# Conditioned layer: adaptive norm, mLSTM and HGRN heads, gated convolutional feed-forward

A Trainium2 kernel in Tile, and a series of changes to it. Each change is traced through the code, then its result is given.

`K.run` traces one layer in three phases: `start` normalises the input and begins the input projection, `mixer` runs the mLSTM and HGRN heads as generators beside the remaining projections, and `tail` finishes the output projection and does the remaining norms and the feed-forward. Weights stream on `nc.sync` into `raw` tiles, ScalarE rounds them into `whi`, VectorE forms the remainder in `wlo`, and TensorE accumulates three products per block into PSUM tiles of tags `mm` and `sd`. The conditioning matrix `w_ada` streams on the same queue in 192 pieces, four to an entry; `ada_step` issues a piece's matmuls into a PSUM tile of tag `ad`, or of tag `sd` for odd entries until `h` is full, and `ada_finish` empties an entry. Deferred work sits in `bg`, which `tick` advances one step at a time and `settle` empties. Tile places all semaphores from the order in which the code reads and writes tiles, and a tile's slot is free again only after its last reader.

## The inputs

The reference program's inputs, by name, type and shape:

~~~text
x_prompt: float32 [1, 256, 2048]
x_sample: float32 [8, 4, 2048]
state_mlstm_C: float32 [1, 8, 4, 128, 256]
state_mlstm_n: float32 [1, 8, 4, 128]
state_mlstm_m: float32 [1, 8, 4]
state_hgrn_S: float32 [1, 8, 8, 128, 128]
cache_ffn_conv: float32 [1, 8, 2, 5504]
c_prompt: float32 [1, 2048]
c_sample: float32 [8, 2048]
hgrn_lb_logits: float32 [2, 1024]
w_ada: float32 [1, 2048, 12288]
b_ada: float32 [1, 12288]
w_in: float32 [1, 2048, 7176]
b_gate_a: float32 [1, 2, 4]
norm_a: float32 [1, 1024]
norm_b: float32 [1, 1024]
w_out: float32 [1, 2048, 2048]
ln1_g: float32 [1, 2048]
ln1_b: float32 [1, 2048]
w_up: float32 [1, 2048, 11008]
conv_w: float32 [1, 3, 5504]
conv_b: float32 [1, 5504]
w_down: float32 [1, 5504, 2048]
ln2_g: float32 [1, 2048]
ln2_b: float32 [1, 2048]
~~~

## The kernel

This version passes the check below. Parts that the changes do not touch are left out, as marked.

~~~python
from contextlib import ExitStack
import numpy as np
import concourse.bacc as bacc
import concourse.bass as bass
import concourse.tile as tile
from concourse import mybir
from concourse.bass_utils import run_bass_kernel_spmd
F32 = mybir.dt.float32
F32R = mybir.dt.float32r
U8 = mybir.dt.uint8
AF = mybir.ActivationFunctionType
ALU = mybir.AluOpType
PSUM = bass.MemoryType.PSUM
P = 128
D = 2048
KT = 16
TP = 256
NB = 8
TS = 4
T = TP + NB * TS
SP0 = T - P
HA, HB = 4, 8
DVA = 256
DFF = 5504
NF = DFF // P
EPS = 1e-5
ALPHA = 2.0 ** 0.25
BIG = 3.0e38
GK = 8
NT = 72
NL = 3
NH = 4
NR = 4
NA = 3
NPRE = 12
WIDTH = 3
SPACING = 5
KG = (2, 2, 4, 4, 4)
NSPLIT = 28
NUP = 3
LEVELS = (1, 2, 4, 8, 16, 32, 64)
CHUNKS = (15, 14, 14)
PK = {}
_o = 0
for _n, _w in (("b_ada", 96), ("norm_a", 8), ("norm_b", 8), ("ln1_g", 16), ("ln1_b", 16), ("ln2_g", 16),
               ("ln2_b", 16), ("conv_w", 3 * NF), ("conv_b", NF), ("lb", 16)):
    PK[_n] = (_o, _o + _w)
    _o += _w
NPK = _o
CC = {}
# ... lines 51 to 54 left out
NCC = _o
def _constants():
    c = np.zeros((P, NCC), np.float32)
    def put(name, a):
        c[: a.shape[0], CC[name][0]:CC[name][1]] = a
# ... lines 60 to 70 left out
    put("i4", np.tile(np.eye(32, dtype=np.float32), (4, 1)))
    put("ii4", np.tile(np.eye(32, 9, dtype=np.float32), (4, 1)))
# ... lines 73 to 76 left out
    rows[:, 1] = np.where(first, -BIG, 0.0)
    lm = np.zeros((P, len(LEVELS), T // 2), np.float32)
    for i, m in enumerate(LEVELS):
        def pair(s, u):
            return (s // (2 * m) == u // (2 * m)) & (s % (2 * m) < m)
        r = p[p % (2 * m) >= m]
        lm[:, i, :P] = np.tile(pair(p[:, None], r[None, :]), (1, 2))
# ... lines 84 to 87 left out
WIN_ORDER = []
for _g in range(4):
    WIN_ORDER += [("a", _g), ("b", 2 * _g), ("b", 2 * _g + 1)]
Y_ORDER = [k for kind, h in WIN_ORDER for k in ((2 * h, 2 * h + 1) if kind == "a" else (8 + h,))]
O_QA, O_KA, O_VA, O_IA, O_FA, O_OA, O_FB, O_QB, O_VB, O_GB = (
    0, 512, 1024, 2048, 2052, 2056, 3080, 4104, 5128, 6152)
def head_cols(kind, h):
    if kind == "a":
        return [O_QA + h * P, O_KA + h * P, O_VA + h * DVA, O_VA + h * DVA + P, O_OA + h * DVA, O_OA + h * DVA + P]
    return [O_FB + h * P, O_QB + h * P, O_VB + h * P, O_GB + h * P]
class K:
    def __init__(self, ctx, tc, i, o):
        self.ctx, self.tc, self.nc, self.i, self.o = ctx, tc, tc.nc, i, o
        self.n = 0
    def nm(self, s):
        self.n += 1
        return f"{s}_{self.n}"
    def tt(self, out, a, b, op, eng=None):
        (eng or self.nc.vector).tensor_tensor(out=out, in0=a, in1=b, op=op)
    def stt(self, out, a, s, b, op0, op1):
        self.nc.vector.scalar_tensor_tensor(out=out, in0=a, scalar=s, in1=b, op0=op0, op1=op1)
    def tsc(self, out, a, s1, s2, op0, op1=None, eng=None):
        kw = {} if op1 is None else {"op1": op1}
        (eng or self.nc.vector).tensor_scalar(out=out, in0=a, scalar1=s1, scalar2=s2, op0=op0, **kw)
    def act(self, out, a, f, **kw):
        self.nc.scalar.activation(out, a, f, **kw)
    def mm(self, out, lhsT, rhs, start, stop, **kw):
        self.nc.tensor.matmul(out, lhsT, rhs, start=start, stop=stop, **kw)
    def ps(self, w, tag="sd"):
        return self.psum.tile([P, w], F32, tag=tag, name=self.nm(tag), bufs={"mm": 2, "ad": 1, "sd": 5}[tag])
    def t288(self, dt=F32):
        return self.misc.tile([P, T], dt, tag="t", name=self.nm("t"), bufs=NT)
    def pk(self, name, j, n=1):
        a = PK[name][0] + j
        return self.pks[:, a:a + n]
    def cst(self, name, rows=P):
        a, b = CC[name]
        return self.cs[:rows, a:b]
    def split(self, src, hi=None, lo=None):
        hi = self.t288(F32R) if hi is None else hi
        lo = self.t288(F32R) if lo is None else lo
        self.nc.scalar.copy(hi, src)
        self.tt(lo, src, hi.bitcast(F32), ALU.subtract)
        return hi, lo
    def queue_weights(self):
        i, q = self.i, []
        for g, ks in enumerate(KG):
            if g == len(KG) - 1:
                q.append(i["w_gate"])
            q += [i[f"w_in_a{g}"][p] for p in range(NSPLIT * ks // GK)]
# ... lines 138 to 140 left out
        q += [i["w_out_b"][z, p] for z in range(2) for p in range(KT // 2)]
        q += [i["w_up_a"][g, p] for g in range(4) for p in range(NUP)]
        j = 0
        for c, nk in enumerate(CHUNKS):
            for n in range(2 * max(j, NUP), 2 * (j + nk)):
                q += [i["w_up_b"][n - 2 * NUP][:, z * GK:(z + 1) * GK] for z in range(2)]
            j += nk
            for n in range(KT):
                q += [i[f"w_down{c}"][n][:, :GK], i[f"w_down{c}"][n][:, GK:]]
        self.wq = q
        self.w_raw, self.w_hi, self.w_lo, self.w_used = [], [], [], 0
    def load_to(self, n):
        while len(self.w_raw) < min(n, len(self.wq)):
            src = self.wq[len(self.w_raw)]
            raw = self.wp.tile([P, 1024], F32, tag="raw", name=self.nm("raw"), bufs=NR)
            w = int(np.prod(src.shape[1:]))
            self.nc.sync.dma_start(raw[:, :w], src.rearrange("p a c -> p (a c)") if len(src.shape) == 3
                                   else src.rearrange("p a b c -> p (a b c)"))
            self.w_raw.append((raw, w))
    def high_to(self, n):
        while len(self.w_hi) < min(n, len(self.wq)):
            self.load_to(len(self.w_hi) + 1)
            raw, w = self.w_raw[len(self.w_hi)]
            hi = self.wp.tile([P, 1024], F32R, tag="whi", name=self.nm("whi"), bufs=NH)
            self.nc.scalar.copy(hi[:, :w], raw[:, :w])
            self.w_hi.append(hi)
    def low_to(self, n):
        while len(self.w_lo) < min(n, len(self.wq)):
            self.high_to(len(self.w_lo) + 1)
            (raw, w), hi = self.w_raw[len(self.w_lo)], self.w_hi[len(self.w_lo)]
            lo = self.wp.tile([P, 1024], F32R, tag="wlo", name=self.nm("wlo"), bufs=NL)
            self.tt(lo[:, :w], raw[:, :w], hi[:, :w].bitcast(F32), ALU.subtract)
            self.w_lo.append(lo)
    def granule(self):
        n = self.w_used
        self.w_used += 1
        self.low_to(n + NL - 1)
        self.high_to(n + NH - 1)
        self.load_to(n + NL + NR - 1)
        return self.w_hi[n], self.w_lo[n]
    def products(self, ps, hl, c0, xs, first, last, w=P):
        hi, lo = hl
        for q, (xh, xl) in enumerate(xs):
            c = slice(c0 + q * w, c0 + (q + 1) * w)
            self.mm(ps, hi[:, c], xh, first and q == 0, False)
            self.mm(ps, hi[:, c], xl, False, False)
            self.mm(ps, lo[:, c], xh, False, last and q == len(xs) - 1)
    def project(self, xs):
        ps = self.ps(T, "mm")
        for k in range(0, len(xs), GK):
            part = xs[k:k + GK]
            self.products(ps, self.granule(), 0, part, k == 0, k + GK >= len(xs))
            self.slot()
        return ps
    def tick(self):
        for g in list(self.bg):
            if next(g, self) is self:
                self.bg.remove(g)
    def slot(self):
        self.tick()
        self.credit += self.rate
        while self.credit >= 1.0:
            self.credit -= 1.0
            self.ada_step()
        self.since += 1
        for g in list(self.active):
            if next(g, self) is self:
                self.active.remove(g)
    def later(self, *fs):
        def run():
            for f in fs:
                f()
                yield
        self.bg.append(run())
    def settle(self):
        while self.bg:
            self.tick()
    def ada_load(self, n):
        while len(self.ad_raw) < min(n, len(self.ad_order) * 4):
            s = len(self.ad_raw)
            ahead = 0 <= s - 8 * 20 < NPRE
            if not ahead and s >= (self.ad_n if s < 8 * 20 else max(self.ad_n, 8 * 20 + NPRE)) + NA:
                break
            if ahead:
                raw = self.pre.tile([P, 4, 256], F32, tag="apre", name=self.nm("apre"), bufs=NPRE)
            else:
                raw = self.wp.tile([P, 4, 256], F32, tag="araw", name=self.nm("araw"), bufs=NA)
            blk, z = self.ad_order[s // 4]
            self.nc.sync.dma_start(raw, self.i["w_ada"][blk, z, s % 4])
            self.ad_raw.append(raw)
    def ada_step(self):
        s = self.ad_n
        if s >= self.ad_stop:
            return
        self.ad_n += 1
        self.ada_load(s + NA)
        raw = self.ad_raw[s]
        g = s % 4
        if g == 0:
            if self.ad_pend is not None and self.ad_pend[0]:
                next(self.ad_pend[1])
            self.ad_ps = self.ps(256, "sd" if s // 4 % 2 and len(self.h) < KT else "ad")
        for q in range(4):
            self.mm(self.ad_ps[32 * q:32 * q + 32], self.csp[:, 4 * g + q, :], raw[:, q, :], g == 0, g == 3)
        if g == 3:
            self.ad_pend = [True, None]
            self.ad_pend[1] = self.ada_finish(*self.ad_order[s // 4], self.ad_ps, self.ad_pend)
            self.bg.append(self.ad_pend[1])
    def ada_finish(self, blk, z, ps, pend):
        sb = self.misc.tile([P, 256], F32, tag="adsb", name=self.nm("adsb"), bufs=2)
# ... lines 251 to 266 left out
    def mp(self, which, n):
        return self.mod[:, 16 * which + n, 0:1]
    def ms(self, which, n):
        return self.mod[:, 16 * which + n, 1:9].unsqueeze(2).to_broadcast([P, NB, TS])
    @staticmethod
    def smp(ap):
        return ap[:, TP:T].rearrange("p (b t) -> p b t", t=TS)
    def rstd_of(self, v, pool=False):
        r, q = self.t288(), self.t288()
        self.act(r, v, AF.Ln)
        self.act(r, r, AF.Exp, scale=-0.5)
        if pool:
            eng = self.nc.gpsimd
            self.tt(q, r, v, ALU.mult, eng=eng)
            self.tt(q, q, r, ALU.mult, eng=eng)
            self.tsc(q, q, -0.5, 1.5, ALU.mult, ALU.add, eng=eng)
            self.tt(r, r, q, ALU.mult, eng=eng)
            return r
        self.tt(q, r, v, ALU.mult)
        self.stt(q, q, -0.5, r, ALU.mult, ALU.mult)
        self.stt(r, q, 1.5, r, ALU.add, ALU.mult)
        return r
    def colsum(self, ps, t, k, n):
        j = 32 * (k % 4)
        self.mm(ps[j:j + 32], self.ones[:, :32], t, k < 4, k >= n - 4)
    def total(self, ps):
        sb = self.t288()
        self.nc.scalar.copy(sb, ps)
        out = self.ps(T)
        self.mm(out, self.ones, sb, True, True)
        return out
    def log1pexp(self, src):
        e = self.t288()
        self.act(e, src, AF.Abs)
        self.act(e, e, AF.Exp, scale=-1.0)
        self.act(e, e, AF.Ln, bias=1.0)
        return e
    def run(self):
        nc, tc, ctx, i = self.nc, self.tc, self.ctx, self.i
        self.misc = ctx.enter_context(tc.tile_pool(name="misc", bufs=1))
        self.wp = ctx.enter_context(tc.tile_pool(name="wp", bufs=1))
        self.psum = ctx.enter_context(tc.tile_pool(name="psum", bufs=1, space=PSUM))
# ... lines 309 to 312 left out
        self.csp = one([P, KT, 32], F32, name="csp")
        self.lm = one([P, len(LEVELS), T // 2], U8, name="lm")
        self.ones = one([P, P], F32, name="ones")
        nc.gpsimd.memset(self.ones, 1.0)
        self.eps = one([P, 1], F32, name="eps")
        nc.gpsimd.memset(self.eps, EPS)
        nc.scalar.preload_act_table_set("natural_log_exp_and_others")
        self.queue_weights()
        self.active, self.bg, self.since, self.credit, self.rate = [], [], 99, 0.0, 0.0
        self.ad_order = [(b, z) for k in range(4) for z in range(2) for b in (k, 4 + k)]
        self.ad_order += [(b, z) for b in range(8, 24) for z in range(2)]
        self.ad_raw, self.ad_n, self.ad_pend, self.h = [], 0, None, []
        self.ad_stop = 8 * 20 - 4
        self.start()
        self.mixer()
        self.tail()
    def start(self):
        nc, i = self.nc, self.i
        ct = self.t288()[:, :KT * 9].rearrange("p (k c) -> p k c", c=9)
        nc.sync.dma_start(ct, i["ct"])
        xs = self.xs = [self.t288() for _ in range(KT)]
        for k in range(KT):
            nc.sync.dma_start(xs[k], i["xt"][:, k, :])
        self.ada_load(NA)
        a, b = CC["cap"][0], PK["b_ada"][1]
        nc.sync.dma_start(self.cs[:, :a], i["cst"][:, :a])
# ... lines 339 to 343 left out
        self.act(e, e, AF.Ln, bias=1.0)
        self.stt(e, ct, 0.0, e, ALU.min, ALU.subtract)
        self.act(e, e, AF.Exp)
        self.tt(self.csp[:, :, 0:9], ct, e, ALU.mult)
# ... lines 348 to 351 left out
        self.tsc(mu, self.total(sm), 1.0 / (32 * D), None, ALU.mult)
        self.ada_step()
        self.ada_step()
        sq = self.ps(T)
        for k in range(KT):
            self.tt(xs[k], xs[k], mu, ALU.subtract, eng=nc.gpsimd if k % 3 == 2 else None)
            s = self.t288()
            if k % 4 == 3:
                self.tt(s, xs[k], xs[k], ALU.mult)
            else:
                self.act(s, xs[k], AF.Square)
            self.colsum(sq, s, k, KT)
            if k % 4 == 1:
                self.ada_step()
        var = self.t288()
        self.tsc(var, self.total(sq), 1.0 / (32 * D), EPS, ALU.mult, ALU.add)
# ... lines 368 to 371 left out
        for _ in range(2):
            self.tick()
            self.ada_step()
        k0, done = 0, 0
        for g, ks in enumerate(KG[:-1]):
            while len(self.h) < k0 + ks:
                self.tick()
            nj = GK // ks
            for p in range(NSPLIT // nj):
                hl = self.granule()
                for j in range(nj):
                    ps = self.ps(T, "sd" if j % 2 else "mm")
                    self.products(ps, hl, j * ks * P, self.h[k0:k0 + ks], True, True)
                    self.tick()
                    self.bg.append(self.partial(self.z[nj * p + j], ps, g == 0))
                for _ in range(2 if done < 13 or done % 3 == 0 else 1):
                    self.ada_step()
                done += 1
            k0 += ks
        while len(self.h) < KT:
            self.tick()
    def partial(self, a, ps, first):
        if first:
            self.nc.scalar.copy(a, ps)
        else:
            self.tt(a, a, ps, ALU.add)
        yield
    def hidden(self, k):
        x = self.xs[k]
        hf = self.t288()
        self.tt(x, x, self.rx, ALU.mult)
        self.tsc(hf[:, :TP], x[:, :TP], self.mp(1, k), self.mp(0, k), ALU.mult, ALU.add)
        self.tt(self.smp(hf), self.smp(x), self.ms(1, k), ALU.mult)
        self.tt(self.smp(hf), self.smp(hf), self.ms(0, k), ALU.add)
        yield
        self.h.append(self.split(hf))
    def mixer(self):
        nc, i = self.nc, self.i
        self.y = [None] * KT
        with self.tc.tile_pool(name="side", bufs=1) as side:
            self.side = side
            self.qm = []
            for j in range(2):
                t = side.tile([P, NB, 32], F32, name=f"qm{j}")
# ... lines 416 to 421 left out
            lmf = side.tile([P, len(LEVELS), T // 2], F32, tag="km", name="lmf", bufs=1)
# ... lines 423 to 430 left out
            todo = []
            pend = [(kh, len(head_cols(*kh))) for kh in WIN_ORDER]
            have = []
            def ready(t):
                have.append(t)
                kh, n = pend[0]
                if len(have) == n:
                    todo.append((self.mlstm if kh[0] == "a" else self.hgrn, kh[1], list(have)))
                    have.clear()
                    pend.pop(0)
            def feed():
                if todo and g not in self.active and len(self.active) < WIDTH and self.since >= SPACING:
                    f, h, zs = todo.pop(0)
                    self.active.append(f(h, zs))
                    self.since = 0
            for p in range(NSPLIT // 2):
                hl = self.granule()
                for j in range(2):
                    ps = self.ps(T, "mm")
                    self.products(ps, hl, j * 512, self.h[12:], True, True)
                    self.tick()
                    self.later(lambda a=self.z[2 * p + j], ps=ps: (self.tt(a, a, ps, ALU.add), ready(a)))
                feed()
                self.slot()
            self.rate = 1.2
            slot = self.slot
            def fed():
                feed()
                slot()
            self.slot = fed
            for n in range(56 - NSPLIT):
                ps = self.project(self.h)
                a = self.t288()
                self.later(lambda a=a, ps=ps: (nc.scalar.copy(a, ps), ready(a)))
            self.r = []
            for n in range(KT):
# ... lines 467 to 470 left out
                nc.scalar.mul(x, x, ALPHA)
                self.later(lambda x=x, ps=ps, n=n: self.gated(x, ps, 2, n))
            self.bg.append(self.constants())
            for p in range(KT // 2):
                hl = self.granule()
                for j in range(2):
                    ps = self.ps(T, "mm")
                    self.products(ps, hl, j * 512, [self.y[k] for k in Y_ORDER[8:12]], True, True)
                    self.tick()
                    self.later(lambda n=2 * p + j, ps=ps: self.gated(self.r[n], ps, 2, n))
                self.slot()
            while todo or self.active:
                self.slot()
            self.settle()
            self.slot = slot
    def hgrn_lb(self):
        side = self.side
        self.lb = side.tile([P, HB], F32, name="lb")
        self.lb1 = side.tile([P, HB], F32, name="lb1")
        m = side.tile([P, HB], F32, name="lbm")
        e = side.tile([P, 2 * HB], F32, name="lbe")
        self.tt(m, self.pk("lb", 0, HB), self.pk("lb", HB, HB), ALU.max)
        for q in range(2):
            self.tt(e[:, q * HB:(q + 1) * HB], self.pk("lb", q * HB, HB), m, ALU.subtract)
# ... lines 495 to 499 left out
    def gates(self, ps):
        nc, i, side = self.nc, self.i, self.side
        H = HA
        row = lambda: self.t288()[:H]
        bg = side.tile([64, 1], F32, name="bg")
        nc.gpsimd.dma_start(bg, i["bg"])
        m0 = side.tile([H, NB], F32, name="m0")
# ... lines 507 to 510 left out
        rp = side.tile([P, T + 72], F32, name="rp")
        self.rp = rp
        nc.gpsimd.memset(rp, 0.0)
        self.em = side.tile([P, T], F32, name="em")
# ... lines 515 to 551 left out
        mo = side.tile([H, 1 + NB], F32, name="mo")
# ... lines 553 to 563 left out
        self.gt = side.tile([P, 5, H], F32, name="gt")
        nc.vector.tensor_copy(self.gt, tp.rearrange("p (a b) -> p a b", b=H))
    def to_token_major(self, src, bank):
        for q, t0 in enumerate((0, P, SP0)):
            self.nc.tensor.transpose(bank[:, q * P:(q + 1) * P], src[:, t0:t0 + P], self.cst("ident"))
    def diagonal(self):
        qm = self.qm[self.nq % len(self.qm)]
        self.nq += 1
        qd = qm.rearrange("p b t -> p (b t)")
        return qm, bass.AP(tensor=qd.tensor, offset=qd.offset, ap=[qd.ap[0], [32 + TS, NB], [1, TS]])
    def carried(self, qm, st, w):
        cp = self.ps(w)
        for b in range(NB):
            j = 32 * (b % 4)
            self.mm(cp[j:j + 32], qm[:, b, :], st[:, b, :], b < 4, b >= 4)
        return cp
    def triple(self):
        return self.side.tile([P, 3, 32], F32, tag="tri", name=self.nm("tri"), bufs=5)
    @staticmethod
    def x3(ap):
        return ap.unsqueeze(1).to_broadcast([P, 3, 32])
    def stack(self, out, src):
        self.nc.tensor.transpose(out[:96], src.rearrange("p a b -> p (a b)"), self.cst("ident"))
    def stacked(self, tp, part):
        t = self.side.tile([96, P], F32R, tag="stk", name=self.nm("stk"), bufs=6)
        self.nc.scalar.copy(t, tp[:96])
        r = slice(32 * part, 32 * part + 32)
        self.tt(t[r], tp[r], t[r].bitcast(F32), ALU.subtract)
        return t
    def masked(self, t):
        vm = self.side.tile([96, NB, P], F32R, tag="km", name=self.nm("vm"), bufs=1)
        self.tt(vm, t.bitcast(F32).unsqueeze(1).to_broadcast([96, NB, P]),
                self.cst("bm3", 96).unsqueeze(2).to_broadcast([96, NB, P]), ALU.mult, eng=self.nc.gpsimd)
        return vm
    def outer(self, k3, vm, x):
        u = self.ps(512)
        self.mm(u, k3, vm[:, 4 * x:4 * x + 4, :], True, True)
        return u
    def update(self, st, decay, u, x):
        for b in range(4 * x, 4 * x + 4):
            self.stt(st(b), st(b), decay(b), u[:, (b % 4) * P:(b % 4 + 1) * P], ALU.mult, ALU.add)
    def mlstm(self, h, z):
        nc, side = self.nc, self.side
        q, k, v0, v1, o0, o1 = z
        SC = float(P) ** -0.5
        c0 = side.tile([P, NB, DVA + 1], F32, tag="c0", name=self.nm("c0"), bufs=1)
        nc.sync.dma_start(c0, self.i["c0"][h])
        vs = side.tile([P, 3, DVA + 1], F32, tag="vsa", name=self.nm("vs"), bufs=1)
# ... lines 612 to 625 left out
        dm = side.tile([P, 416], F32, tag="s416", name=self.nm("dm"), bufs=4)
# ... lines 627 to 631 left out
        sc = side.tile([P, NB], F32, tag="sc", name=self.nm("sc"), bufs=2)
# ... lines 633 to 646 left out
        kw = side.tile([P, 2, P], F32, tag="kw", name=self.nm("kw"), bufs=2)
# ... lines 648 to 657 left out
        ci = side.tile([P, DVA + 1], F32, tag="cia", name=self.nm("ci"), bufs=1)
# ... lines 659 to 669 left out
        def attend(lhs, lci):
            o = self.ps(T)
            self.mm(o[:, 0:TP], lhs(0), s[:, 0:TP], True, False)
            self.mm(o[:, P:TP], lhs(1), s[:, TP:384], False, False)
            self.mm(o[:, TP:T], lhs(2), s[:, 384:416], False, False)
            self.mm(o[:, TP:T], lci, self.cst("i4"), False, True)
            return o
        den = attend(lambda a: self.ones, ci[:, DVA:DVA + 1].to_broadcast([P, P]))
        yield
        co = side.tile([P, DVA + 1], F32, tag="co", name=self.nm("co"), bufs=1)
# ... lines 680 to 716 left out
        na = side.tile([P, 2 * NB], F32, tag="na", name=self.nm("na"), bufs=2)
# ... lines 718 to 736 left out
    def hgrn(self, h, z):
# ... lines 738 to 742 left out
        c, k = self.t288(), self.t288()
        self.stt(c, f, 0.0, lse, ALU.min, ALU.subtract)
        self.stt(k, f, 0.0, lse, ALU.max, ALU.add)
        self.act(c, c, AF.Exp)
        self.act(k, k, AF.Exp, scale=-1.0)
# ... lines 748 to 752 left out
        def v4(ap, m):
            w = T if m < TS else TP
            return ap[:, :w].rearrange("p (n z m) -> p n z m", z=2, m=m)
        xs = {}
        def decays(m):
            x = xs[m] = self.t288()
            c4, x4 = v4(c, m), v4(x, m)
            self.act(x4[:, :, 1, :], c4[:, :, 1, :], AF.Exp)
            if m == 1:
                nc.gpsimd.tensor_copy(x4[:, :, 0, :], v4(k, m)[:, :, 0, :])
            else:
                end = c4[:, :, 0, m - 1:m].to_broadcast(list(c4[:, :, 0, :].shape))
                self.tt(x4[:, :, 0, :], end, c4[:, :, 0, :], ALU.subtract)
                self.act(x4[:, :, 0, :], x4[:, :, 0, :], AF.Exp)
        def weigh(m):
            x4, c4 = v4(xs[m], m), v4(c, m)
            end = c4[:, :, 0, m - 1:m].to_broadcast(list(c4[:, :, 0, :].shape))
            self.tt(c4[:, :, 1, :], c4[:, :, 1, :], end, ALU.add)
            self.tt(x4[:, :, 1, :], x4[:, :, 1, :], v4(q, m)[:, :, 1, :], ALU.mult)
            if m > 1:
                self.tt(x4[:, :, 0, :], x4[:, :, 0, :], v4(k, m)[:, :, 0, :], ALU.mult, eng=nc.gpsimd)
        def scores(m):
            x = xs.pop(m)
            if m == P:
                p = self.ps(P)
                self.mm(p, x[:, :P], x[:, P:TP], True, True)
                return p
            w = (T if m < TS else TP) // 2
            p = self.ps(w)
            x4 = v4(x, m)
# ... lines 783 to 788 left out
        def select(m, p):
            as3 = lambda ap: ap.rearrange("p (n m) -> p n m", m=m)
            w = (T if m < TS else TP) // 2
            nc.vector.copy_predicated(v4(a, m)[:, :, 1, :], as3(self.lm[:, LEVELS.index(m), :w]), as3(p))
        vs = side.tile([P, 3, P], F32, tag="vs", name=self.nm("vs"), bufs=WIDTH)
# ... lines 794 to 798 left out
        a = side.tile([P, 416], F32, tag="s416", name=self.nm("a"), bufs=4)
# ... lines 800 to 809 left out
        eb = side.tile([P, 2, NB, TS], F32, tag="eb", name=self.nm("eb"), bufs=WIDTH)
# ... lines 811 to 813 left out
        s0 = side.tile([P, NB, P], F32, tag="s0", name=self.nm("s0"), bufs=2)
# ... lines 815 to 835 left out
        ci = side.tile([P, P], F32, tag="ci", name=self.nm("ci"), bufs=WIDTH)
# ... lines 837 to 853 left out
        yield
        st = lambda b: s0[:, b, :]
        dc = lambda b: eb[:, 0, b, TS - 1:TS]
        select(32, p)
        weigh(P)
# ... lines 859 to 871 left out
        nc.scalar.copy(a[:, T:T + P], p)
        self.stt(lg, g, 0.0, lg, ALU.min, ALU.subtract)
        self.act(lg, lg, AF.Exp)
        kt = self.ps(TP)
# ... lines 876 to 878 left out
        kwt = side.tile([P, 2, P], F32, tag="kw", name=self.nm("kwt"), bufs=2)
# ... lines 880 to 893 left out
        self.mm(sn, kwt[:, 1, :], vs[:, 1, :], False, True)
        yield
        so = side.tile([P, P], F32, tag="so", name=self.nm("so"), bufs=1)
        nc.scalar.copy(so, sn)
        nc.gpsimd.dma_start(self.o["sp"][h], so)
        ss = self.ps(T)
        self.mm(ss, self.ones, sq, True, True)
        yield
        var = self.t288()
        self.tsc(var, ss, 1.0 / P, EPS, ALU.mult, ALU.add)
        rs = self.rstd_of(var, pool=True)
        yield
        yield
        y = self.t288()
        self.stt(y, of, self.pk("norm_b", h), rs, ALU.mult, ALU.mult)
        self.tt(y, y, lg, ALU.mult)
        self.y[8 + h] = self.split(y)
    def gated(self, r, src, which, n):
        self.stt(r[:, :TP], src[:, :TP], self.mp(which, n), r[:, :TP], ALU.mult, ALU.add)
        t = self.side_t()
        self.tt(t, self.smp(src), self.ms(which, n), ALU.mult)
        self.tt(self.smp(r), self.smp(r), t, ALU.add)
    def side_t(self):
        return self.misc.tile([P, NB, TS], F32, tag="gt", name=self.nm("gt"), bufs=3)
    def moments(self, ws, wq, st):
        nc, r = self.nc, self.r
        pv = self.ps(T)
        for n in range(4):
            while st["ready"] <= n:
                yield
            self.colsum(pv, r[n], n, 4)
        yield
        sb = self.t288()
        nc.scalar.copy(sb, pv)
        yield
        p = self.ps(T)
        self.mm(p, self.ones, sb, True, True)
        yield
        piv = self.t288()
        nc.scalar.mul(piv, p, 1.0 / (32 * 4 * P))
        yield
        s1, s2 = st["sums"] = self.ps(T), self.ps(T)
        squared, centred, k, done = [], 0, 0, 0
        while done < KT:
            for n, s in squared:
                q = slice(32 * (n % 4), 32 * (n % 4) + 32)
                self.mm(s1[q], ws(n), r[n], n < 4, n >= KT - 4)
                self.mm(s2[q], wq(n), s, n < 4, n >= KT - 4)
                done += 1
            squared = []
            while k < min(centred, st["ready"]) and len(squared) < 2:
                s = self.t288()
                self.act(s, r[k], AF.Square)
                squared.append((k, s))
                k += 1
            for eng in (nc.vector, nc.gpsimd):
                if centred < KT:
                    self.tt(r[centred], r[centred], piv, ALU.subtract, eng=eng)
                    centred += 1
            yield
    def closing(self, n, ps, which, st):
        self.gated(self.r[n], ps, which, n)
        yield
        st["ready"] = n + 1
    def pick(self, src, w=None, tag="sd"):
        p = self.ps(T, tag)
        w = self.cst("i4")[:, 0:1] if w is None else w
        self.mm(p, w.to_broadcast([P, P]), src, True, True)
        return p
    def rsqrt(self, v, eps, between=None):
        r, q = self.t288(), self.t288()
        self.act(r, v, AF.Ln, bias=eps)
        self.act(r, r, AF.Exp, scale=-0.5)
        if between:
            between()
        self.stt(q, v, eps, r, ALU.add, ALU.mult)
        self.stt(q, q, -0.5, r, ALU.mult, ALU.mult)
        self.stt(r, q, 1.5, r, ALU.add, ALU.mult)
        return r
    def deviation(self, a1, a2):
        d, v = self.t288(), self.t288()
        self.nc.scalar.mul(d, a1, 1.0 / D)
        self.act(v, a1, AF.Square, scale=1.0 / D)
        self.stt(v, a2, 1.0 / D, v, ALU.mult, ALU.subtract)
        return d, v
    def constants(self):
        nc, one = self.nc, self.misc.tile
        X = mybir.AxisListType.X
# ... lines 982 to 1015 left out
            self.stt(self.k4[:, w:w + 1], i4[:, 0:1], self.kd[:, c:c + 1], i4[:, w:w + 1], ALU.mult, ALU.add)
        self.tsc(self.kd[:, 3:4], kp[:, 3:4], 1.0 / D, EPS, ALU.mult, ALU.add)
    def norms(self):
        nc, r = self.nc, self.r
        s1, s2 = self.sums
        c1, c2 = self.t288(), self.t288()
        nc.scalar.copy(c1, s1)
        nc.vector.tensor_copy(c2, s2)
        a1, a2 = self.pick(c1), self.pick(c2)
        col = lambda t, w: t[:, w:w + 1]
        a4, a5 = self.pick(c2, col(self.cst("i4"), 1)), self.pick(c1, col(self.k4, 2))
        a3, a6 = self.pick(c1, col(self.k4, 1)), self.pick(c1, col(self.k4, 3), "mm")
        self.low_to(self.w_used + NUP)
        def unit(n=3):
            self.tick()
            for _ in range(n):
                self.ada_step()
        unit(4)
        d, v = self.deviation(a1, a2)
        def f0(k):
            self.tt(r[k], r[k], d, ALU.subtract, eng=nc.gpsimd)
        def f1(k):
            self.stt(r[k], r[k], self.pk("ln1_g", k), r1, ALU.mult, ALU.mult)
        for k in range(3):
            f0(k)
        e4 = self.t288()
        def between():
            self.tt(e4, a5, d, ALU.mult)
            self.tt(e4, a4, e4, ALU.subtract)
        r1 = self.rsqrt(v, self.eps, between)
        unit(4)
        m2, q = self.t288(), self.t288()
        self.stt(m2, a3, 1.0 / D, r1, ALU.mult, ALU.mult)
        self.act(q, m2, AF.Square)
        self.tt(e4, e4, r1, ALU.mult)
        self.tt(e4, e4, a6, ALU.add)
        self.tt(e4, e4, r1, ALU.mult)
        self.stt(q, e4, 1.0 / D, q, ALU.mult, ALU.subtract)
        unit(3)
        r2 = self.rsqrt(q, self.kd[:, 3:4], lambda: [f1(k) for k in range(2)])
        unit(4)
        h2, ts, hf = self.h2, {}, {}
        def f2(k):
            t = ts[k] = self.t288()
            self.stt(t, r[k], self.bm[:, k:k + 1], m2, ALU.add, ALU.subtract)
            self.tt(t, t, r2, ALU.mult)
        def f3(k):
            t = ts.pop(k)
            h = hf[k] = self.t288()
            self.act(h[:, :TP], t[:, :TP], AF.Identity, scale=self.mp(4, k), bias=self.mp(3, k))
            u = self.side_t()
            self.tt(u, self.smp(t), self.ms(4, k), ALU.mult, eng=nc.gpsimd)
            self.tt(self.smp(h), u, self.ms(3, k), ALU.add, eng=nc.gpsimd)
            self.act(r[k], r[k], AF.Identity, scale=ALPHA, bias=self.ba[:, k:k + 1])
        ups = [self.ps(T, "sd" if n % 2 or n > 2 else "mm") for n in range(2 * NUP)]
        base = self.w_used
        todo = [(0, z, p) for z in range(2) for p in range(NUP)] + [(g, 2, p) for g in range(1, 4) for p in range(NUP)]
        def product():
            g, z, p = todo.pop(0)
            if z == 2:
                hl, k, nk = self.granule(), 4 * g, 4
            else:
                n = base + p
                hl, k, nk = (self.w_hi[n], self.w_lo[n]), 2 * z, 2
                self.w_used += z
            for j in range(2):
                self.products(ups[2 * p + j], hl, j * 512 + k % 4 * P, h2[k:k + nk], k == 0, k + nk == KT)
        for s in range(KT + 10):
            for f, lag in ((f0, 3), (f1, 2), (f2, 0), (f3, -1)):
                if (3 if f is f0 else 2 if f is f1 else 0) <= s + lag < KT:
                    f(s + lag)
            if 2 <= s < KT + 2:
                h2.append(self.split(hf.pop(s - 2)))
            for _ in range(3 if todo and todo[0][0] == 0 else 1):
                if todo and len(h2) >= 4 * todo[0][0] + (4 if todo[0][1] else 2):
                    product()
            self.tick()
        assert not todo
        return ups
    def tail(self):
        nc, i, r = self.nc, self.i, self.r
        with self.tc.tile_pool(name="pre", bufs=1) as self.pre:
            self.ad_stop = 8 * 24
            st = {"ready": 0}
            pad = lambda ws: lambda n: ws[n // 8][:, n % 8, :]
            self.bg.append(self.moments(pad(self.ws), pad(self.wsq), st))
            for p in range(KT // 2):
                hl = self.granule()
                for j in range(2):
                    ps = self.ps(T, "mm")
                    self.products(ps, hl, j * 512, [self.y[k] for k in Y_ORDER[12:]], True, True)
                    self.tick()
                    self.bg.append(self.closing(2 * p + j, ps, 2, st))
                while self.ad_n < min(8 * 20, 8 * 20 - 4 + 2 * p):
                    self.ada_step()
                self.ada_load(8 * 20 + min(NPRE + NA, 2 * p))
            self.settle()
            self.sums = st["sums"]
            self.h2 = h2 = []
            ups = self.norms()
        with self.tc.tile_pool(name="fin", bufs=1) as fin:
            self.rate = 0.5
            cache = fin.tile([P, NF, NB, 2], F32, name="cache")
            nc.gpsimd.dma_start(cache, i["cache"])
            co = fin.tile([P, NF, 18], F32, name="convo")
            W = TP + 6 * NB
            exts = []
            for j in range(3):
                e = fin.tile([P, W + 2], F32, name=f"ext{j}")
                nc.gpsimd.memset(e[:, 0:2], 0.0)
                exts.append(e)
            def convolve(j, pa, cv, wait=0):
                for _ in range(wait):
# ... lines 1129 to 1142 left out
            def gate(j, cv, pu, ff, wait=0):
                for _ in range(wait):
                    yield
                f = self.t288()
                self.tt(f[:, :TP], cv[:, :TP], pu[:, :TP], ALU.mult)
                cs = bass.AP(tensor=cv.tensor, offset=cv.offset + TP + 2, ap=[cv.ap[0], [6, NB], [1, TS]])
                self.tt(self.smp(f), cs, self.smp(pu), ALU.mult)
                yield
                ff[j] = (self.split(f, *(fin.tile([P, T], F32R, tag="ff", name=self.nm("ff"), bufs=31) for _ in range(2))))
            j0 = 0
            for ci, nk in enumerate(CHUNKS):
                ff = [None] * nk
                for j in range(j0, j0 + nk):
                    cv = fin.tile([P, W], F32, tag="cv", name=self.nm("cv"), bufs=3)
                    if j < NUP:
                        self.bg.append(convolve(j, ups[2 * j], cv, j))
                        self.bg.append(gate(j, cv, ups[2 * j + 1], ff, j + 3))
                        if j == 0:
                            self.tick()
                        continue
                    pa = self.project(h2)
                    self.bg.append(convolve(j, pa, cv))
                    pu = self.project(h2)
                    self.bg.append(gate(j - j0, cv, pu, ff))
                last = ci == len(CHUNKS) - 1
                if ci == 0:
                    while self.ad_n < 8 * 24:
                        self.ada_step()
                if last:
                    st = {"ready": 0}
                    one = lambda n: self.ones[:, :32]
                    self.bg.append(self.moments(one, one, st))
                for n in range(KT):
                    ps = self.ps(T, "mm")
                    self.products(ps, self.granule(), 0, ff[:GK], True, False)
                    self.slot()
                    if n == 0:
                        while None in ff:
                            self.tick()
                        if last:
                            nc.scalar.preload_act_table_set("natural_log_exp_and_others")
                    self.products(ps, self.granule(), 0, ff[GK:], False, True)
                    self.slot()
                    if last:
                        self.bg.append(self.closing(n, ps, 5, st))
                    else:
                        self.later(lambda n=n, ps=ps: self.gated(r[n], ps, 5, n))
                j0 += nk
            self.settle()
            nc.gpsimd.dma_start(self.o["conv"], co)
            c1, c2 = self.t288(), self.t288()
            nc.scalar.copy(c1, st["sums"][0])
            nc.vector.tensor_copy(c2, st["sums"][1])
            d, v = self.deviation(self.pick(c1), self.pick(c2))
            rs = self.rsqrt(v, self.eps)
            eng = [nc.gpsimd if k % 3 == 2 else nc.vector for k in range(KT)]
            def scale(k):
                self.tt(r[k], r[k], rs, ALU.mult, eng=eng[k])
            self.tt(d, d, rs, ALU.mult)
            for k in range(3):
                scale(k)
            for k in range(KT):
                self.tt(r[k], r[k], d, ALU.subtract, eng=eng[k])
                if k + 3 < KT:
                    scale(k + 3)
                g, b = self.pk("ln2_g", k), self.pk("ln2_b", k)
                if k > 10 and k % 2:
                    self.tsc(r[k], r[k], g, b, ALU.mult, ALU.add)
                else:
                    self.act(r[k], r[k], AF.Identity, scale=g, bias=b)
                nc.sync.dma_start(self.o["y"][:, k, :], r[k])
def _tiles(w, ncol):
    k = w.shape[0] // P
    return np.ascontiguousarray(w.reshape(k, P, ncol, P).transpose(2, 1, 0, 3))
def _features(a):
    a = np.asarray(a)
    f = a.shape[-1]
    a = a.reshape(a.shape[:-1] + (f // P, P))
    n = a.ndim
    return np.ascontiguousarray(a.transpose((n - 1, n - 2) + tuple(range(n - 2))))
def prepare(inp):
# ... lines 1224 to 1255 left out
    arr["w_up_a"] = np.ascontiguousarray(
        wu[:2 * NUP].reshape(NUP, 2, P, 4, 4, P).transpose(3, 0, 2, 1, 4, 5))
    arr["w_up_b"] = np.ascontiguousarray(wu[2 * NUP:])
    k0 = 0
    for c, nk in enumerate(CHUNKS):
# ... lines 1261 to 1281 left out
OUTS = {
# ... lines 1283 to 1285 left out
def build(arr):
    nc = bacc.Bacc("TRN2", target_bir_lowering=False, num_devices=1)
    i = {k: nc.dram_tensor(k, v.shape, mybir.dt.from_np(v.dtype), kind="ExternalInput").ap() for k, v in arr.items()}
    o = {k: nc.dram_tensor("o_" + k, s, F32, kind="ExternalOutput").ap() for k, s in OUTS.items()}
    with tile.TileContext(nc) as tc:
        with tc.manual_schedule(), ExitStack() as ctx:
            K(ctx, tc, i, o).run()
    return nc
# ... lines 1294 to 1306 left out
def kernel(**inputs):
    arr = prepare(inputs)
    nc = build(arr)
    r = run_bass_kernel_spmd(nc, [arr], core_ids=[0])
    return finish({k: r.results[0]["o_" + k] for k in OUTS})
~~~

## The check

Each version is built for the chip and then run in the instruction-level simulator with its race detector on. The run must end, and the outputs must be finite and agree with the reference within bounds. A version can fail by a data race (a PSUM bank conflict among them), a semaphore race, a deadlock, NaN or inf, wrong values, a read of memory that it has not written, or a refusal by the build. The simulator fills memory that was never written with NaN and refuses most reads of bytes that still belong to an earlier tile. Tile gives a tile its slot at its first write; tiles of one tag take their slots in the order in which the code first writes them, while other ready work may be reordered; a deadlock over slots is found when the kernel is built.

## Change 1, to the kernel above

~~~diff
--- before.py
+++ after.py
@@ -32,7 +32,6 @@
 NH = 4
 NR = 4
 NA = 3
-NPRE = 12
 WIDTH = 3
 SPACING = 5
 KG = (2, 2, 4, 4, 4)
@@ -218,19 +217,13 @@
     def ada_load(self, n):
         while len(self.ad_raw) < min(n, len(self.ad_order) * 4):
             s = len(self.ad_raw)
-            ahead = 0 <= s - 8 * 20 < NPRE
-            if not ahead and s >= (self.ad_n if s < 8 * 20 else max(self.ad_n, 8 * 20 + NPRE)) + NA:
-                break
-            if ahead:
-                raw = self.pre.tile([P, 4, 256], F32, tag="apre", name=self.nm("apre"), bufs=NPRE)
-            else:
-                raw = self.wp.tile([P, 4, 256], F32, tag="araw", name=self.nm("araw"), bufs=NA)
+            raw = self.wp.tile([P, 4, 256], F32, tag="araw", name=self.nm("araw"), bufs=NA)
             blk, z = self.ad_order[s // 4]
             self.nc.sync.dma_start(raw, self.i["w_ada"][blk, z, s % 4])
             self.ad_raw.append(raw)
     def ada_step(self):
         s = self.ad_n
-        if s >= self.ad_stop:
+        if s >= 4 * len(self.ad_order):
             return
         self.ad_n += 1
         self.ada_load(s + NA)
@@ -322,7 +315,6 @@
         self.ad_order = [(b, z) for k in range(4) for z in range(2) for b in (k, 4 + k)]
         self.ad_order += [(b, z) for b in range(8, 24) for z in range(2)]
         self.ad_raw, self.ad_n, self.ad_pend, self.h = [], 0, None, []
-        self.ad_stop = 8 * 20 - 4
         self.start()
         self.mixer()
         self.tail()
@@ -903,7 +895,6 @@
         self.tsc(var, ss, 1.0 / P, EPS, ALU.mult, ALU.add)
         rs = self.rstd_of(var, pool=True)
         yield
-        yield
         y = self.t288()
         self.stt(y, of, self.pk("norm_b", h), rs, ALU.mult, ALU.mult)
         self.tt(y, y, lg, ALU.mult)
@@ -1025,12 +1016,8 @@
         col = lambda t, w: t[:, w:w + 1]
         a4, a5 = self.pick(c2, col(self.cst("i4"), 1)), self.pick(c1, col(self.k4, 2))
         a3, a6 = self.pick(c1, col(self.k4, 1)), self.pick(c1, col(self.k4, 3), "mm")
-        self.low_to(self.w_used + NUP)
-        def unit(n=3):
-            self.tick()
-            for _ in range(n):
-                self.ada_step()
-        unit(4)
+        for _ in range(4):
+            self.ada_step()
         d, v = self.deviation(a1, a2)
         def f0(k):
             self.tt(r[k], r[k], d, ALU.subtract, eng=nc.gpsimd)
@@ -1043,7 +1030,7 @@
             self.tt(e4, a5, d, ALU.mult)
             self.tt(e4, a4, e4, ALU.subtract)
         r1 = self.rsqrt(v, self.eps, between)
-        unit(4)
+        self.tick()
         m2, q = self.t288(), self.t288()
         self.stt(m2, a3, 1.0 / D, r1, ALU.mult, ALU.mult)
         self.act(q, m2, AF.Square)
@@ -1051,9 +1038,9 @@
         self.tt(e4, e4, a6, ALU.add)
         self.tt(e4, e4, r1, ALU.mult)
         self.stt(q, e4, 1.0 / D, q, ALU.mult, ALU.subtract)
-        unit(3)
         r2 = self.rsqrt(q, self.kd[:, 3:4], lambda: [f1(k) for k in range(2)])
-        unit(4)
+        for _ in range(4):
+            self.ada_step()
         h2, ts, hf = self.h2, {}, {}
         def f2(k):
             t = ts[k] = self.t288()
@@ -1070,6 +1057,7 @@
         ups = [self.ps(T, "sd" if n % 2 or n > 2 else "mm") for n in range(2 * NUP)]
         base = self.w_used
         todo = [(0, z, p) for z in range(2) for p in range(NUP)] + [(g, 2, p) for g in range(1, 4) for p in range(NUP)]
+        self.low_to(base + NUP)
         def product():
             g, z, p = todo.pop(0)
             if z == 2:
@@ -1094,8 +1082,7 @@
         return ups
     def tail(self):
         nc, i, r = self.nc, self.i, self.r
-        with self.tc.tile_pool(name="pre", bufs=1) as self.pre:
-            self.ad_stop = 8 * 24
+        with self.tc.tile_pool(name="fin", bufs=1) as fin:
             st = {"ready": 0}
             pad = lambda ws: lambda n: ws[n // 8][:, n % 8, :]
             self.bg.append(self.moments(pad(self.ws), pad(self.wsq), st))
@@ -1106,14 +1093,14 @@
                     self.products(ps, hl, j * 512, [self.y[k] for k in Y_ORDER[12:]], True, True)
                     self.tick()
                     self.bg.append(self.closing(2 * p + j, ps, 2, st))
-                while self.ad_n < min(8 * 20, 8 * 20 - 4 + 2 * p):
+                while self.ad_n < min(8 * 20, 8 * 20 - 14 + 2 * p):
                     self.ada_step()
-                self.ada_load(8 * 20 + min(NPRE + NA, 2 * p))
+            while self.ad_n % 4:
+                self.ada_step()
             self.settle()
             self.sums = st["sums"]
             self.h2 = h2 = []
             ups = self.norms()
-        with self.tc.tile_pool(name="fin", bufs=1) as fin:
             self.rate = 0.5
             cache = fin.tile([P, NF, NB, 2], F32, name="cache")
             nc.gpsimd.dma_start(cache, i["cache"])
@@ -1179,8 +1166,6 @@
                     if n == 0:
                         while None in ff:
                             self.tick()
-                        if last:
-                            nc.scalar.preload_act_table_set("natural_log_exp_and_others")
                     self.products(ps, self.granule(), 0, ff[GK:], False, True)
                     self.slot()
                     if last:
@@ -1190,6 +1175,7 @@
                 j0 += nk
             self.settle()
             nc.gpsimd.dma_start(self.o["conv"], co)
+            nc.scalar.preload_act_table_set("natural_log_exp_and_others")
             c1, c2 = self.t288(), self.t288()
             nc.scalar.copy(c1, st["sums"][0])
             nc.vector.tensor_copy(c2, st["sums"][1])
~~~

The change drops the `pre` pool, `NPRE` and `ad_stop`, streams all `w_ada` pieces through `araw`, opens `fin` earlier, and moves several ticks, steps and loads. Two things are to be checked: whether each `araw` DMA from `ada_load` takes a slot whose matmuls were already issued, and whether `ada_finish` has written every `mod` column that `norms` reads before `f3` reads it.

The printed callers of `ada_load` are now `self.ada_load(NA)` in `start` and `self.ada_load(s + NA)` in `ada_step`. A step on piece s therefore leaves the list ending at piece s + 2 or at the last piece, with at most one new `araw` tile per step. The tag has 3 slots, so piece s + 2 takes the slot of piece s - 1. The four matmuls reading piece s - 1, under `for q in range(4)`, were issued by the preceding step, so the DMA waits on nothing later in the code.

`f3` reads `mod` through `mp` and `ms` with 3 and 4, which is columns 48 to 79. The 48 entries of 256 features cover 96 columns, two each. Blocks 12 to 19 hold columns 48 to 79, and block 19 with z = 1 is entry 39, pieces 156 to 159.

At p = 7 the target `min(8 * 20, 8 * 20 - 14 + 2 * p)` is 160, so piece 159 is issued. `while self.ad_n % 4:` completes any entry already begun. Each entry's `ada_finish` is in `bg`, and `self.settle()` exhausts it before `self.norms()`.

Verdict: it passes the check.

Result: the version passed the check.

## Change 2, to the kernel above

~~~diff
--- before.py
+++ after.py
@@ -32,7 +32,7 @@
 NH = 4
 NR = 4
 NA = 3
-NPRE = 12
+NPRE = 10
 WIDTH = 3
 SPACING = 5
 KG = (2, 2, 4, 4, 4)
@@ -903,7 +903,6 @@
         self.tsc(var, ss, 1.0 / P, EPS, ALU.mult, ALU.add)
         rs = self.rstd_of(var, pool=True)
         yield
-        yield
         y = self.t288()
         self.stt(y, of, self.pk("norm_b", h), rs, ALU.mult, ALU.mult)
         self.tt(y, y, lg, ALU.mult)
@@ -1025,12 +1024,8 @@
         col = lambda t, w: t[:, w:w + 1]
         a4, a5 = self.pick(c2, col(self.cst("i4"), 1)), self.pick(c1, col(self.k4, 2))
         a3, a6 = self.pick(c1, col(self.k4, 1)), self.pick(c1, col(self.k4, 3), "mm")
-        self.low_to(self.w_used + NUP)
-        def unit(n=3):
-            self.tick()
-            for _ in range(n):
-                self.ada_step()
-        unit(4)
+        unit = lambda: (self.tick(), [self.ada_step() for _ in range(4)])
+        unit()
         d, v = self.deviation(a1, a2)
         def f0(k):
             self.tt(r[k], r[k], d, ALU.subtract, eng=nc.gpsimd)
@@ -1043,7 +1038,7 @@
             self.tt(e4, a5, d, ALU.mult)
             self.tt(e4, a4, e4, ALU.subtract)
         r1 = self.rsqrt(v, self.eps, between)
-        unit(4)
+        unit()
         m2, q = self.t288(), self.t288()
         self.stt(m2, a3, 1.0 / D, r1, ALU.mult, ALU.mult)
         self.act(q, m2, AF.Square)
@@ -1051,9 +1046,9 @@
         self.tt(e4, e4, a6, ALU.add)
         self.tt(e4, e4, r1, ALU.mult)
         self.stt(q, e4, 1.0 / D, q, ALU.mult, ALU.subtract)
-        unit(3)
+        unit()
         r2 = self.rsqrt(q, self.kd[:, 3:4], lambda: [f1(k) for k in range(2)])
-        unit(4)
+        unit()
         h2, ts, hf = self.h2, {}, {}
         def f2(k):
             t = ts[k] = self.t288()
@@ -1070,6 +1065,7 @@
         ups = [self.ps(T, "sd" if n % 2 or n > 2 else "mm") for n in range(2 * NUP)]
         base = self.w_used
         todo = [(0, z, p) for z in range(2) for p in range(NUP)] + [(g, 2, p) for g in range(1, 4) for p in range(NUP)]
+        self.low_to(base + NUP)
         def product():
             g, z, p = todo.pop(0)
             if z == 2:
@@ -1106,9 +1102,9 @@
                     self.products(ps, hl, j * 512, [self.y[k] for k in Y_ORDER[12:]], True, True)
                     self.tick()
                     self.bg.append(self.closing(2 * p + j, ps, 2, st))
-                while self.ad_n < min(8 * 20, 8 * 20 - 4 + 2 * p):
+                while self.ad_n < min(8 * 20, 8 * 20 - 14 + 2 * p):
                     self.ada_step()
-                self.ada_load(8 * 20 + min(NPRE + NA, 2 * p))
+                self.ada_load(8 * 20 + min(NPRE, 2 * p))
             self.settle()
             self.sums = st["sums"]
             self.h2 = h2 = []
~~~

The change cuts `NPRE` to 10, drops one `hgrn` yield, makes every `unit` four `ada_step` calls, moves `low_to`, and alters the `tail` pacing. Two things are to be checked: whether every `apre` tile is loaded and read before the `pre` pool closes, and whether `ada_load` has appended `ad_raw[s]` whenever `ada_step` indexes it.

`ad_stop` is `8 * 20 - 4` until `tail` raises it, so the last earlier step is piece 155, which loads up to piece 157; no `apre` tile is asked for before `self.pre` exists. At p = 7 the step target is 160 and `ad_n` becomes exactly 160. The following `self.ada_load(8 * 20 + min(NPRE, 2 * p))` asks for 170, so pieces 160 to 169 are loaded, ten tiles in ten slots. The four `unit()` calls in `norms` make 16 steps, pieces 160 to 175. All ten `apre` tiles are read inside the `with` block.

`ada_step` raises `ad_n` to s + 1 before it calls `ada_load`. The `break` needs a list length of at least `ad_n` plus `NA`, which is s + 4, and otherwise the loop runs to s + 3 or to the full 192. In both cases `ad_raw[s]` exists.

The same bound serves `araw`. Below 160 the furthest piece that the call in `tail` loads is `ad_n` + 2, in the slot of piece `ad_n` - 1, already multiplied; a step on piece s loads no further than s + 2, in the slot of s - 1. Pieces 170 to 172 take the slots of 157 to 159, and 173 takes that of 170 one step after its matmuls.

Verdict: it passes the check.

Result: the version passed the check.

## Change 3, on top of change 1

~~~diff
--- before.py
+++ after.py
@@ -895,6 +895,7 @@
         self.tsc(var, ss, 1.0 / P, EPS, ALU.mult, ALU.add)
         rs = self.rstd_of(var, pool=True)
         yield
+        yield
         y = self.t288()
         self.stt(y, of, self.pk("norm_b", h), rs, ALU.mult, ALU.mult)
         self.tt(y, y, lg, ALU.mult)
@@ -1016,8 +1017,12 @@
         col = lambda t, w: t[:, w:w + 1]
         a4, a5 = self.pick(c2, col(self.cst("i4"), 1)), self.pick(c1, col(self.k4, 2))
         a3, a6 = self.pick(c1, col(self.k4, 1)), self.pick(c1, col(self.k4, 3), "mm")
-        for _ in range(4):
-            self.ada_step()
+        self.low_to(self.w_used + NUP)
+        def unit(n=3):
+            self.tick()
+            for _ in range(n):
+                self.ada_step()
+        unit(4)
         d, v = self.deviation(a1, a2)
         def f0(k):
             self.tt(r[k], r[k], d, ALU.subtract, eng=nc.gpsimd)
~~~

The change restores a second yield in `hgrn`, and in `norms` calls `low_to` earlier and runs a tick before the first four `ada_step` calls. Two things are to be checked: whether the earlier `low_to` finds `raw`, `whi` and `wlo` slots whose readers are already issued, and whether the tiles `hgrn` holds across the added yield keep their slots until `y` is written.

Let base be `w_used` when `norms` starts. The last `granule` call, for base - 1, left the lists ending at lo base, hi base + 1 and raw base + 4. `self.low_to(self.w_used + NUP)` therefore makes lo base + 1, lo base + 2 and hi base + 2, and loads no raw tile. With `NL = 3` the two lo tiles take the slots of lo base - 2 and base - 1; with `NH = 4` the hi tile takes that of hi base - 2. `products` in `tail` at p = 6 and 7 issued their last readers. `self.settle()` left `bg` empty, so the added tick does nothing.

After the added yield `hgrn` still reads `of`, `rs` and `lg` in its two instructions on `y`. Tile releases a slot only after every accessor, so the other generators advanced by that `slot` call cannot take these. The body and its `t` requests are then those of the printed kernel under `NT = 72`; the `ada_step` calls interleaved in `mixer` ask for `araw` and `ad`, not `t`.

Verdict: it passes the check.

Result: the version passed the check.

## Change 4, on top of change 2

~~~diff
--- before.py
+++ after.py
@@ -218,10 +218,7 @@
     def ada_load(self, n):
         while len(self.ad_raw) < min(n, len(self.ad_order) * 4):
             s = len(self.ad_raw)
-            ahead = 0 <= s - 8 * 20 < NPRE
-            if not ahead and s >= (self.ad_n if s < 8 * 20 else max(self.ad_n, 8 * 20 + NPRE)) + NA:
-                break
-            if ahead:
+            if 0 <= s - 8 * 20 < NPRE:
                 raw = self.pre.tile([P, 4, 256], F32, tag="apre", name=self.nm("apre"), bufs=NPRE)
             else:
                 raw = self.wp.tile([P, 4, 256], F32, tag="araw", name=self.nm("araw"), bufs=NA)
~~~

The change removes the early `break` from `ada_load`, so that it loads every piece up to its argument `n`. Two things are to be checked: whether each `araw` DMA requested by `tail` reuses a slot whose `ada_step` matmuls precede it in the code, and whether weight loads queued behind it on `nc.sync` are not needed before that slot is released.

Through `mixer`, `ad_stop` is `8 * 20 - 4`, so `ad_n` enters `tail` at 156 or less. At p = 0 the step target is 146, and the `ada_load` call then asks for every piece below 160. Tag `araw` has 3 slots, so piece 159 waits while 156, 157 and 158 hold them. `ada_step` reaches piece 156 only when the target passes 156, at p = 6.

Call the granule of p = 0 number n. Its `load_to` ended at raw n + 5. Raw n + 6 is requested at p = 1, on `nc.sync` behind piece 159, and the Trainium skill's DMA page puts semaphore waits on the issuing sequencer.

At p = 5 `low_to` queues lo n + 6 on VectorE, a strict FIFO, ahead of the `gated` that reads p = 4's second `mm` tile. That tile and p = 5's first hold both `mm` slots, so p = 5's second product stops TensorE before the p = 6 `ada_step`. Piece 159 waits for 156's matmuls, they for an `mm` slot, the slot for raw n + 6, and raw n + 6 for piece 159.

Verdict: it deadlocks.

Result: the version deadlocked.

~~~text
DeadlockException: Deadlock detected!
Tile araw_1725_8851 (needed by I-8852, InstDMACopy from kernel.py::226) is waiting for a slot of tag 'araw' of pool 'wp' (bufs=3); all of that tag's slots are held by araw_1624_8308, araw_1633_8360, araw_1724_8849.
Tile mm_1772_9066 (needed by I-9067, InstMatmult from kernel.py::115) is waiting for a slot of tag 'mm' of pool 'psum' (bufs=2); all of that tag's slots are held by mm_1760_9016, mm_1768_9045.
If the tiles on a line above must be live at the same time, raise bufs= for their tag or give some of them another tag.
  line 1302, in kernel: nc = build(arr)
  line 1283, in build: with tile.TileContext(nc) as tc:
~~~
